# A change to a kernel

A Trainium2 kernel in raw Bass. Each change is traced through the code before it is run; then its result is given, and at the end why.

## The inputs

From the reference program:

~~~python
D_MODEL = 1024
BATCH = 1
SEQ = 512
DEPTH = 2
SSM_GROUP = 16
N_GROUPS = D_MODEL // SSM_GROUP
SSM_STATE = 64
N_HEADS = 16
HEAD_DIM = D_MODEL // N_HEADS
ATTN_DIM = N_HEADS * HEAD_DIM
D_FF = 4 * D_MODEL
Q_BLOCK = 128
N_A_LAYERS = DEPTH // 2
N_B_LAYERS = DEPTH - N_A_LAYERS
RMS_EPS = 1e-6
DT_MIN = 1e-3
DT_MAX = 1e-1
DEPTH_2 = 1
MEM_LEN = 256
DIFF_HEADS = 8
DIFF_HEAD_DIM = 64
DIFF_V_DIM = 2 * DIFF_HEAD_DIM
DIFF_QK_WIDTH = DIFF_HEADS * 2 * DIFF_HEAD_DIM
DIFF_WIDTH = DIFF_HEADS * DIFF_V_DIM
CONV_WIDTH = D_MODEL
CONV_K = 3
MEM_HEADS = 4
MEM_HEAD_DIM = 256
MEM_WIDTH = MEM_HEADS * MEM_HEAD_DIM
N_BRANCH = 3
D_FF_2 = 4 * D_MODEL
NORM_EPS = 1e-6
MASK_VALUE = -1e30
SPLIT_SIZES = (DIFF_QK_WIDTH, DIFF_QK_WIDTH, DIFF_WIDTH, 3 * CONV_WIDTH, MEM_WIDTH, N_BRANCH * D_MODEL)
SPLIT_POINTS = tuple(int(v) for v in np.cumsum(SPLIT_SIZES)[:-1])
PROJ_WIDTH = int(sum(SPLIT_SIZES))
_drawn_inputs = setup_inputs
def setup_inputs(seed=0):
    out = dict(first_inputs(seed))
    for name, value in second_inputs(seed + 1).items():
        if name != "x":
            out[name + "_2"] = value
    return out
def setup_inputs(seed=0):
    import zlib
    import numpy as np
    out = dict(_drawn_inputs(seed))
    spreads = {}
    factors = {'ssm_a_re': 64.0,
     'norm_mem_g_2': 8.0,
     'q_norm_g_2': 6.577,
     'k_norm_g_2': 6.163,
     'lam_k1_2': 2.997,
     'lam_q2_2': 24.141,
     'lam_k2_2': 64.0,
     'subln_g_2': 11.855,
     'mq_norm_g_2': 8.0,
     'mk_norm_g_2': 8.0,
     'norm_mlp_g_2': 3.802}
    for name, (base, spread) in spreads.items():
        noise = np.random.default_rng([zlib.crc32(name.encode()), seed]).standard_normal(out[name].shape)
        drawn = base * np.exp(spread * noise) if base else spread * noise
        out[name] = __import__('jax').numpy.asarray(drawn.astype(out[name].dtype))
    for name, factor in factors.items():
        out[name] = (out[name] * factor).astype(out[name].dtype)
    return out
~~~

## The kernel

This version passes the check below. Parts that the changes do not touch are left out, as marked.

~~~python
import math
from contextlib import ExitStack
import numpy as np
import concourse.bass as bass
from concourse import mybir
F32 = mybir.dt.float32
F32R = mybir.dt.float32r
BF16 = mybir.dt.bfloat16
ACT = mybir.ActivationFunctionType
ALU = mybir.AluOpType
AX = mybir.AxisListType
P = 128
D = 1024
L = 512
KC = D // P
# ... lines 16 to 37 left out
for _m in ("mlp1", "mlp2", "mlp3"):
    if _m == "mlp2":
        STAGES += [("fox_f", 1), ("fox_qkv", 24), ("fox_o", 8)]
    if _m == "mlp3":
        STAGES += [("dif_q", 8), ("dif_k", 8), ("dif_v", 8), ("conv", 24), ("dif_o", 16), ("conv_o", 16),
# ... lines 43 to 45 left out
FIRST, COUNT, NSLAB = {}, dict(STAGES), 0
for _n, _c in STAGES:
    FIRST[_n] = NSLAB
    NSLAB += _c
RAW = 4
MEM_SLABS, MEM_PAIRS, MEM_ROWS = 16, 8, 4
VECS = ["mlp0", "mix1", "kv", "mlp1", "final", "mix_2", "memg", "mlp_2", "cw0", "cw1", "cw2", "bg0", "bg1", "bg2"]
COLS = ["bf", "qg", "kg", "sub", "mq0", "mq1", "mk0", "mk1", "sgn"]
E_OFF = [P * n * (n + 1) // 2 for n in range(TB)]
PERS = [D, 256, 128]
LAM_INIT = 0.8 - 0.6 * math.exp(-0.3 * 0)
class Slab:
    def __init__(self, at, idx, it, body):
        self.at, self.idx, self.it, self.body = at, idx, it, body
    def done(self, d=0):
        n = self.at + d + 1
        return n if self.it is None else self.it * self.body + n
    def raw_full(self, d=0):
        n = 16 * ((self.at + d) // RAW + 1)
        return n if self.it is None else self.it * (16 * self.body // RAW) + n
    def chunk(self, per=1):
        n = self.idx // per
# ... lines 68 to 74 stand in the diff
    def up(self, sem, by=1):
        self.n[sem] = self.n.get(sem, 0) + by
        return self.now(sem)
    def now(self, sem, d=0):
        n = self.n.get(sem, 0) + d
        return n if self.it is None or not self.per.get(sem) else self.it * self.per[sem] + n
def loop(eng, cnt, times, per):
    before = {s: cnt.n.get(s, 0) for s in per}
    with eng.Fori(0, times) as it:
        cnt.it, cnt.per = it, per
        yield it
        cnt.it, cnt.per = None, {}
        for s, k in per.items():
            assert cnt.n.get(s, 0) - before[s] == k, (s, cnt.n.get(s, 0) - before[s], k)
            cnt.n[s] = before[s] + k * times
def slabs(eng, cnt, name, per, body=4, peel=0):
    first, count = FIRST[name], COUNT[name]
    if first + count == NSLAB:
        peel = count // body
    for s in range(min(peel * body, count)):
        yield Slab(first + s, s, None, 0)
    turns = count // body - peel
    if count % body or turns < 2:
        for s in range(peel * body, count):
            yield Slab(first + s, s, None, 0)
        return
    for it in loop(eng, cnt, turns, per):
        for s in range(body):
            yield Slab(first + peel * body + s, peel * body + s, it, body)
def two_blocks(nc, a):
    ctx = ExitStack()
    base = 16512
    KB = 1024
    def at(name, off, shape, dt=F32):
        return nc.alloc_sbuf_tensor_at(name, [P] + list(shape), dt, offset=base + off)
# ... lines 110 to 114 left out
    P1, P2, P3, P4 = (64 + 32 * i for i in range(4))
    XH, XL = at("x_hi", P1 * KB, [KC, L], F32R), at("x_lo", (P1 + 16) * KB, [KC, L], F32R)
    AH, AL = at("a_hi", P2 * KB, [KC, L], F32R), at("a_lo", (P2 + 16) * KB, [KC, L], F32R)
    QH, QL = at("q_hi", P3 * KB, [KC, L], F32R), at("q_lo", (P3 + 16) * KB, [KC, L], F32R)
    KH, KL = at("k_hi", P4 * KB, [KC, L], F32R), at("k_lo", (P4 + 16) * KB, [KC, L], F32R)
    VH2, VL2 = at("v2_hi", P2 * KB, [TB, D], F32R), at("v2_lo", (P2 + 16) * KB, [TB, D], F32R)
# ... lines 121 to 134 left out
    XQ, XQG = at("x_sq", P2 * KB, [KC, L]), at("x_gain_sq", (P2 + 16) * KB, [KC, L])
    MX = at("mem_x", P2 * KB, [KC, ML])
    KR, VR = at("mem_k_raw", (P2 + 8) * KB, [KC, ML]), at("mem_v_raw", (P2 + 16) * KB, [MB, D])
    M_E = at("mem_e", (P2 + 8) * KB, [TB, ML])
    M_PH, M_PL = at("mem_ph", (P2 + 16) * KB, [MB, L], F32R), at("mem_pl", (P2 + 20) * KB, [MB, L], F32R)
# ... lines 140 to 149 left out
    S = ss("ssm_s", G * NK * 4, [G, NK])
# ... lines 151 to 174 left out
    LT = at("lam_t", soL, [4, G])
    ZB = at("z_b", P1 * KB, [KC, L])
    so = 192 * KB
    lim = 229344 - base
    def sm(name, shape, dt=F32):
        nonlocal so
        n = int(np.prod(shape)) * 4
        n += -n % 32
        so += n
        assert so <= lim, (name, so, lim)
        return at(name, so - n, shape, dt)
    RB = sm("rms", [L])
    T, T2, SQ, ACC, PSQ = (sm(n, [L]) for n in ("t", "t2", "sq", "acc", "psq"))
    VAL = at("val", (P2 + 28) * KB, [L])
    ident = sm("ident", [P])
    onesr, bo64 = sm("ones", [P], F32R), sm("ones64", [P], F32R)
    onesd = onesr[:].bitcast(F32)
# ... lines 192 to 197 stand in the diff
    vec = {n: VECT[:, i, :] for i, n in enumerate(VECS)}
    col = {n: COLT[:, i:i + 1] for i, n in enumerate(COLS)}
    lamv = at("lam_v", (P4 + 31) * KB, [4 * HD])
    mx, sums, rs = sm("mx", [2, TB]), sm("sums", [2, TB]), sm("rs", [2, TB])
    lam2, nlam, epsc = sm("lam2", [2]), sm("nlam", [1]), sm("epsc", [len(PERS) + 1])
    vec["final_mix"] = sm("final_mix", [KC])[:]
    MBUF = (T, VAL, at("val2", (P2 + 24) * KB, [L]), at("val3", (P2 + 30) * KB, [L]))
    MG = [at(f"mem_gate{i}", (P2 + off) * KB, [L]) for i, off in enumerate((0, 2, 4, 6, 12, 14, 24, 30))]
    MRB = at("mem_rms", (P2 + 26) * KB, [ML])
    MSQ = at("mem_sq", (P2 + 27) * KB, [ML])
    MT2, KACC = at("mem_t", P2 * KB, [ML]), at("mem_acc", (P2 + 1) * KB, [ML])
    KSQ = at("mem_k_sq", (P2 + 2) * KB, [2 * ML])
    KEYR, KEYT = at("key_rms", (P2 + 28) * KB, [MB]), at("key_t", (P2 + 28) * KB + 32, [MB])
    SA = {}
    for tile, names in ((T2, "logdt are aim gain skip dt er zr"), (SQ, "th ph sin cos n den"),
                        (ACC, "t0 t1 wr wi s1 s2 s3 num"), (T, "w_si_r w_si_i skip_g rms_a root")):
        for i, n in enumerate(names.split()):
# ... lines 215 to 217 left out
    with ctx:
# ... lines 219 to 223 left out
        TRP = ctx.enter_context(nc.psum_tensor("tr", [P, 2 * 512], F32))
        TR = [TRP[:, 0:512], TRP[:, 512:1024], pb("tr2")]
        AUX = TR[2]
        MS = [SC[qb // 2][:, qb % 2 * ML:(qb % 2 + 1) * ML] for qb in range(TB)]
        MO = (SC[2], TR[2])
# ... lines 229 to 234 left out
        KEYM = TR[1][:, 0:MB * HD].rearrange("p (b c) -> p b c", b=MB)[:, :, 0]
        MB_OF = [TR[0], TR[1], TR[2], TR[2], SC[2], TR[2], SC[0], TR[0]]
        WB = (LIN[0], LIN[1], TR[0], TR[1], SC[2], TR[2], SC[0], SC[1])
# ... lines 238 to 241 left out
        s_used, s_evac = sem("slab_used"), sem("slab_evac")
        s_x, s_hid = sem("x_ready"), sem("hid_ready")
        s_t, s_h = sem("t_ready"), sem("h_ready")
        s_step, s_astep, s_pstep = sem("dve_step"), sem("act_step"), sem("pool_step")
        s_in = [sem(f"in{i}") for i in range(7)]
        s_out = sem("out_written")
        s_ss, s_ms, s_v, s_rt = sem("sumsq_ready"), sem("meansq_ready"), sem("var_ready"), sem("root_ready")
        s_sig, s_sq, s_tp = sem("sig_ready"), sem("square_ready"), sem("transposed")
        s_const = sem("consts_ready")
        s_sqh = sem("square_hi")
# ... lines 252 to 283 left out
        def _(sp):
# ... lines 285 to 339 left out
            def loads(first, last):
                with sp.Fori(first // RAW, last // RAW) as it:
# ... lines 342 to 344 left out
            def forget_rows(pair, par):
# ... lines 346 to 351 left out
                for r, (dst, src) in enumerate(((FQB, FPH), (FQB, FPL), (FKB, FNH), (FKB, FNL))):
                    sp.dma_start(dst[f + r:f + r + 1, par, :].bitcast(F32), src[h:h + 1, :].bitcast(F32)).then_inc(s_frow[par], 16)
            qkv0 = FIRST["fox_qkv"]
            first, last = (qkv0 + 6) // RAW * RAW, -(-(qkv0 + 30) // RAW) * RAW
            loads(RAW, first)
            for n in range(first, last):
# ... lines 358 to 371 left out
        def _(pe):
# ... lines 373 to 392 left out
            def mean_square(cols=L, wait=True):
                pe.wait_ge(s_ss, c.up(s_ss))
                nc.tensor.matmul(AUX[:, 0:cols], onesd, ACC[:, 0:cols], start=True, stop=True).then_inc(s_ms, 1)
# ... lines 396 to 399 left out
            def stage(name, xh, xl, cols=L, ready=None, norm=False, mid=None, mid_at=3):
                first = ready is not None
                second = None
                for sl in slabs(pe, c, name, {}, peel=int(first)):
                    if second is not None:
                        linear(sl, xh, xl, cols, second, None, 2)
                    else:
                        linear(sl, xh, xl, cols, mid if first else None, ready if first else None, mid_at)
                    second = mean_square if first and norm else None
                    first = False
# ... lines 410 to 432 left out
            for h in range(2):
                pe.wait_ge(s_usq, h + 1)
                for b in range(h * BATCHES // 2, (h + 1) * BATCHES // 2):
                    last = nc.tensor.matmul(AUX[:], bo16, USQ[:, b * GB:(b + 1) * GB, :].rearrange("p g k -> p (g k)"),
# ... lines 437 to 524 left out
            for part in (range(0, KC - 2), range(KC - 2, KC)):
                for i in range(2):
                    glu_part(Slab(FIRST["glu"] + i, i, None, 0), part)
# ... lines 528 to 544 left out
            def to_keys(name, xh, xl, cols=L, blocks=TB, first=None, behind=None):
                def turn(t, x_seen):
                    pe.wait_ge(s_x, x_seen)
                    for b in range(blocks):
                        last = nc.tensor.transpose(TR[0][:, b * P:(b + 1) * P], t[:, b * P:(b + 1) * P], ident[:])
                    last.then_inc(s_tp, 1)
                before = None
                for sl in slabs(pe, c, name, {s_x: 4}, peel=1):
# ... lines 553 to 555 left out
                    linear(sl, xh, xl, cols, mid if before else first)
# ... lines 557 to 576 left out
            def causal_transposes(E):
                for qb in (q for bank in BANKS for q in bank):
                    off = E_OFF[qb]
                    pe.wait_ge(s_p, c.up(s_p))
                    for kb in range(qb + 1):
                        bank, o, _ = prob_place(kb)
                        o += (qb - kb) * P
                        last = nc.tensor.transpose(TR[bank][:, o:o + P], E[:, off:off + P], ident[:])
# ... lines 585 to 602 left out
            def values_turn():
                for b in range(TB):
                    last = nc.tensor.transpose(TR[1][:, b * P:(b + 1) * P], T2[:, b * P:(b + 1) * P], ident[:])
                last.then_inc(s_tp, 1)
            qkv = [Slab(FIRST["fox_qkv"] + i, i, None, 0) for i in range(COUNT["fox_qkv"])]
            def probs_out(pair, par):
                out = TR[0]
# ... lines 610 to 624 left out
            early = [Slab(FIRST["fox_o"] + i, i, None, 0) for i in range(2)]
# ... lines 626 to 662 left out
                pe.wait_ge(s_sum, 2 * pair + 1)
                causal_transposes(F_E[1])
                if more:
                    linear(nxt[2], AH, AL)
                probs_out(pair, 1)
                pe.wait_ge(s_e, c.up(s_e, TB))
                if more:
                    fox_scores(2 * pair + 2)
                    pe.wait_ge(s_evac, nxt[2].done())
                    values_turn()
            c.up(s_x, HEADS)
            for sl in early:
                fox_o_part(sl, range(KC - 1, KC))
            for i in range(2, COUNT["fox_o"]):
                linear(Slab(FIRST["fox_o"] + i, i, None, 0), QH, QL)
            mlp("mlp2")
            def final_mean_squares():
# ... lines 680 to 692 stand in the diff
                    if n == 1:
                        mids[3] = final_mean_squares
                    if n == QK - 1:
                        before_last()
                    linear(Slab(FIRST["dif_q"] + n, n, None, 0), XH, XL, mid=mids, ready=None if n else ready)
                return {mean_at(QK - 1) % KC: qk_mean(QK - 1)}
            def mem_queries(before_last):
                def mean(i):
                    return {KC - 1: lambda: square_sums((TR[0], AUX)[i // 2 % 2], onesr, SQH, i % 2 == 0, i % 2 == 1)}
                for n in range(KC):
                    if n == KC - 1:
                        before_last()
                    linear(Slab(FIRST["mem_q"] + n, n, None, 0), XH, XL, mid=mean(n - 1) if n else None)
                return mean(KC - 1)
            def dif_scores(h, comp):
                rows = slice(HD * comp, HD * comp + HD)
                for bank in BANKS:
# ... lines 710 to 724 left out
            tail = to_keys("dif_v", XH, XL, first=tail, behind=second_scores)
            def head_mean_square():
                square_sums(AUX, onesr, HSQH)
            for h in range(DH):
                linear(Slab(FIRST["conv"] + 3 * h, 3 * h, None, 0), XH, XL, mid=head_mean_square if h else tail, mid_at=2 if h else 3)
                linear(Slab(FIRST["conv"] + 3 * h + 1, 3 * h + 1, None, 0), XH, XL)
# ... lines 731 to 736 left out
                linear(Slab(FIRST["conv"] + 3 * h + 2, 3 * h + 2, None, 0), XH, XL)
                pe.wait_ge(s_pl, c.up(s_pl, 3))
                causal_values(TR[0], VH2, VL2, D_PH, D_PL, slice(h * P, (h + 1) * P))
# ... lines 740 to 756 left out
            for mb in range(MB):
                last = nc.tensor.matmul(TR[1][:, mb * HD:(mb + 1) * HD], ACC[:, mb * P:(mb + 1) * P], onesd[:, 0:HD],
                                        start=(mb == 0), stop=(mb == MB - 1))
            last.then_inc(s_keym, 1)
            def key_means():
                pe.wait_ge(s_ksq, c.up(s_ksq))
                for j in range(2):
                    last = nc.tensor.matmul(AUX[:, 0:ML], onesd, KSQ[:, j * ML:(j + 1) * ML], start=(j == 0), stop=(j == 1))
# ... lines 765 to 784 left out
            def mem_gate(i, mid=None):
                linear(Slab(FIRST["mem_g"] + i, i, None, 0), XH, XL, mid=mid)
# ... lines 787 to 792 left out
            for h in range(MH):
# ... lines 794 to 798 left out
                for qb in range(TB):
                    pe.wait_ge(s_p, c.up(s_p))
                    for kb in range(MB):
                        last = nc.tensor.transpose(TR[kb][:, qb * P:(qb + 1) * P], M_E[:, qb, kb * P:(kb + 1) * P], ident[:])
# ... lines 803 to 820 left out
        def _(act):
            c = Counts()
            def split_hi(sl):
                if sl.at + 2 >= NSLAB: return
                b, r = (sl.at + 2) % 2, (sl.at + 2) % RAW
                act.wait_ge(s_raw[r], sl.raw_full(2))
                if sl.at >= 0:
                    act.wait_ge(s_used, sl.done())
                nc.scalar.activation(WH[:, b, :], raw[:, r, :], ACT.Copy).then_inc(s_hi, 1)
            def f32(ap):
                return ap.bitcast(F32)
            def hi(dst, src, scale=1.0):
                nc.scalar.activation(dst, src, ACT.Copy, scale=scale).then_inc(s_h, 1)
            def root(y, ms, per=D, ready=s_ms):
# ... lines 835 to 838 left out
            def root_and_half_square(y, ms, t, per):
                root(y, ms, per)
                act.wait_ge(s_rt, c.now(s_rt))
                nc.scalar.activation(t, y, ACT.Square, scale=0.5 ** 0.5).then_inc(s_rt, 1)
# ... lines 843 to 854 left out
            for h in range(2):
                g = slice(h * G // 2, (h + 1) * G // 2)
                nc.scalar.activation(USQ[:, g, :], U[:, g, :], ACT.Square).then_inc(s_usq, 1)
# ... lines 858 to 866 left out
            for first, x, y in ((0, XT, YT), (1, XTP, YTP)):
                if first:
# ... lines 869 to 872 left out
                j = slice(first, first + CH)
# ... lines 874 to 883 left out
            for half, src in ((slice(0, NS), BBr), (slice(NS, P), BBi)):
                nc.scalar.activation(B0[half], src[half], ACT.Copy).then_inc(s_b0, 1)
            mem_read(1)
            def inflow_weights(b):
# ... lines 888 to 890 left out
                for j in range(2):
                    nc.scalar.activation(WI[b % 2][:, 4 * j:4 * j + 4, :].rearrange("p g n -> p (g n)"), TR[j][:], ACT.Copy).then_inc(s_wi, 1)
# ... lines 893 to 920 left out
            def z_split(h):
                act.wait_ge(s_zb[h], 16)
                for k in range(h * KC // ZP, (h + 1) * KC // ZP):
                    hi(QH[:, k, :], ZB[:, k, :])
# ... lines 925 to 928 left out
            split_hi(Slab(-2, 0, None, 0))
            z_split(0)
            z_split(1)
            split_hi(Slab(-1, 0, None, 0))
# ... lines 933 to 940 left out
            for sl in slabs(act, c, "glu", {s_t: 2}, peel=1):
                split_hi(sl)
                if sl.idx % 2:
                    n = sl.chunk(2)
                    act.wait_ge(s_used, sl.done())
                    nc.scalar.activation(SQ[:].rearrange("p (b i j) -> p j i b", i=SI, j=CH),
                                         LIN[sl.at % 2][:].rearrange("p (j i b) -> p j i b", j=CH, i=SI), ACT.Sigmoid).then_inc(s_sig, 1)
                    act.wait_ge(s_t, c.up(s_t))
                    hi(row(XH, n), row(R, n), gain("mlp0", n))
            def mlp(name, next_gain, squares=False):
                buf = (AH, QH)
                for part in ("up0", "up1", "down0", "up2", "down1", "up3", "down2", "down3"):
                    q = int(part[-1])
                    up = part[:-1] == "up"
                    for sl in slabs(act, c, f"{name}.{part}", {s_t: 4} if up else {}, peel=int(part == "up0")):
                        split_hi(sl)
                        if part == "up0" and sl.idx == 0:
                            root(RB[:], AUX[:])
                        if up:
                            act.wait_ge(s_t, c.up(s_t))
                            hi(row(buf[q % 2], sl.chunk()), T2[:])
                        elif q == QUARTERS - 1 and next_gain:
                            act.wait_ge(s_evac, sl.done())
                            n = sl.chunk()
                            for g, dst in next_gain:
                                hi(row(dst, n), row(R, n), gain(g, n))
                            if squares:
                                nc.scalar.activation(row(XQ, n), row(R, n), ACT.Square).then_inc(s_xq, 1)
                                nc.scalar.activation(row(XQG, n), row(R, n), ACT.Square, scale=gain("final", n)).then_inc(s_xq, 1)
            mlp("mlp1", (("mix1", XH), ("kv", AH)))
            def keys(name, dst, blocks=TB, behind=None):
                for sl in slabs(act, c, name, {s_tp: 4}, peel=int(behind is not None)):
                    split_hi(sl)
# ... lines 974 to 976 left out
                    hi(dst[:, 0:blocks, bass.ds(sl.chunk() * P, P)], TR[0][:, 0:blocks * P].rearrange("p (b d) -> p b d", b=blocks))
            split_hi(Slab(FIRST["fox_f"], 0, None, 0))
            root(RB[:], AUX[:])
            act.dma_start(lamv[:], a["lamv"]).then_inc(s_in[3], 16)
            hd = slice(0, HEADS)
            def fox_slab(j):
                return Slab(FIRST["fox_qkv"] + j, j, None, 0)
            def fox_q_hi(j):
                act.wait_ge(s_evac, fox_slab(j).done())
                for par in range(2):
                    hi(FQB[HALF[par], par, :], T[HALF[par], :])
                    nc.scalar.activation(FQA[HALF[par], par, :], T[HALF[par], :], ACT.Copy).then_inc(s_dup, 1)
            def fox_k_hi(j):
                act.wait_ge(s_evac, fox_slab(j).done())
                for par in range(2):
                    hi(FKA[HALF[par], par, :], T[HALF[par], :])
# ... lines 993 to 999 left out
            split_hi(fox_slab(0))
# ... lines 1001 to 1007 left out
            def causal_hi(dst):
                act.wait_ge(s_tp, c.up(s_tp))
                for bank, n in ((0, L), (1, L), (2, 2 * P)):
                    nc.scalar.activation(dst[:, bank * L:bank * L + n], TR[bank][:, 0:n], ACT.Copy).then_inc(s_ph, 1)
            FOLD = (SQ, PSQ)
            def fox_fold(par):
                act.wait_ge(s_o, c.up(s_o))
                nc.scalar.activation(FOLD[par][0:HD, :], TR[0][HD:P, :], ACT.Copy).then_inc(s_fold, 1)
# ... lines 1016 to 1018 left out
            def fox_v_hi(par):
                act.wait_ge(s_tp, c.up(s_tp))
                hi(FV[:, par].rearrange("p b h e -> p (b h) e")[:, :, 0:HD], TR[1][:].rearrange("p (n d) -> p n d", d=HD))
            fox_q_hi(0)
            split_hi(fox_slab(1))
            fox_k_hi(1)
            split_hi(fox_slab(2))
            causal_exps(F_E[0])
            fox_v_hi(0)
            for pair in range(HEADS // 2):
                more, j = pair + 1 < HEADS // 2, 3 * pair + 3
                if more:
                    split_hi(fox_slab(j))
# ... lines 1032 to 1034 left out
                if more:
                    fox_q_hi(j)
                    split_hi(fox_slab(j + 1))
# ... lines 1038 to 1041 left out
                if more:
                    split_hi(fox_slab(j + 2))
                fox_fold(1)
                fox_out(1, pair)
                if more:
                    causal_exps(F_E[0])
                    fox_v_hi((pair + 1) % 2)
            def residual_hi(name, g):
                for sl in slabs(act, c, name, {}):
                    split_hi(sl)
                    act.wait_ge(s_evac, sl.done())
                    hi(row(XH, sl.chunk()), row(R, sl.chunk()), gain(g, sl.chunk()))
            act.wait_ge(s_v, c.up(s_v))
            nc.scalar.activation(lam2[:], lam2[:], ACT.Exp).then_inc(s_rt, 1)
            c.up(s_rt)
            residual_hi("fox_o", "mlp1")
            act.wait_ge(s_gfm, 1)
            mlp("mlp2", (("final_mix", XH),), True)
# ... lines 1060 to 1089 stand in the diff
            keys("dif_v", VH2, behind=lambda: causal_exps(D_E[1], 1))
            def mem_queries(before_last):
                def group_his(g):
                    for i in range(2 * g, 2 * g + 2):
                        act.wait_ge(s_t, c.up(s_t))
                        hi(KH[:, i, :], MBUF[i % 4][:])
                for n in range(KC):
                    if n == KC - 1:
                        before_last()
                    if n % 2:
                        act.wait_ge(s_ms, c.up(s_ms))
                    elif n:
                        root_and_half_square(ACC[:], (TR[0], AUX)[(n // 2 - 1) % 2][:], T2[:], 2 * P)
                    split_hi(Slab(FIRST["mem_q"] + n, n, None, 0))
                    act.wait_ge(s_evac, FIRST["mem_q"] + n + 1)
                    squares(MBUF[n % 4])
                    if n and n % 2 == 0:
                        group_his(n // 2 - 1)
                root_and_half_square(ACC[:], AUX[:], T2[:], 2 * P)
                group_his(KC // 2 - 1)
            def dif_out(n):
                act.wait_ge(s_t, c.up(s_t))
                hi(QH[:, n, :], T[:])
            for h in range(DH):
                conv = [Slab(FIRST["conv"] + 3 * h + i, 3 * h + i, None, 0) for i in range(3)]
                if h:
                    causal_exps(D_E[1], 1)
                    root_and_half_square(ACC[:], AUX[:], T2[:], 2 * HD)
                    dif_out(h - 1)
                split_hi(conv[0])
                split_hi(conv[1])
# ... lines 1121 to 1123 left out
                split_hi(conv[2])
                act.wait_ge(s_t, c.up(s_t))
                hi(KH[:, h, :], CY[:, h, :])
                act.wait_ge(s_o, c.up(s_o))
                nc.scalar.activation(T[:], TR[0][:], ACT.Copy).then_inc(s_oh, 1)
                nc.scalar.activation(HSQH[:], TR[0][:], ACT.Square).then_inc(s_sqh, 1)
                nc.scalar.activation(SQ[:], TR[0][:], ACT.Square).then_inc(s_sqh, 1)
            root_and_half_square(ACC[:], AUX[:], T2[:], 2 * HD)
# ... lines 1132 to 1144 left out
            def mixed(name, b):
                for sl in slabs(act, c, name, {s_mg: 2}, peel=1):
                    split_hi(sl)
                    if sl.idx % 2 == 0:
                        act.wait_ge(s_evac, sl.done())
                        nc.scalar.activation(SQ[:], T[:], ACT.Sigmoid, bias=gain(b, sl.chunk(2))).then_inc(s_sig, 1)
# ... lines 1151 to 1155 left out
            root(MRB[:], AUX[:, 0:ML])
# ... lines 1157 to 1160 left out
            def conv_out():
                act.wait_ge(s_krt, 1)
                for sl in slabs(act, c, "conv_o", {s_mg: 2, s_kt: 1, s_km: 1, s_kn: 1}):
                    split_hi(sl)
                    h = sl.chunk(4)
                    if sl.idx % 2 == 0:
                        act.wait_ge(s_evac, sl.done())
                        nc.scalar.activation(SQ[:], T[:], ACT.Sigmoid, bias=gain("bg1", sl.chunk(2))).then_inc(s_sig, 1)
                    else:
                        c.up(s_mg)
                    if sl.idx % 4 == 0:
                        act.wait_ge(s_kt, c.up(s_kt))
                        nc.scalar.activation(KSQ[:], heads(KR, h), ACT.Square).then_inc(s_ksq, 1)
# ... lines 1174 to 1177 left out
                    if sl.idx % 4 == 2:
                        act.wait_ge(s_km, c.up(s_km))
                        nc.scalar.activation(KACC[:], AUX[:, 0:ML], ACT.Abs_reciprocal_sqrt, bias=epsc[:, 1:2]).then_inc(s_kroot, 1)
# ... lines 1181 to 1191 left out
            for h in range(MH):
                split_hi(Slab(FIRST["mem_g"] + 2 * h, 2 * h, None, 0))
                act.wait_ge(s_tp, c.up(s_tp))
                for kb in range(MB):
                    nc.scalar.activation(M_PH[:, kb, :], TR[kb][:], ACT.Copy).then_inc(s_ph, 1)
                if h + 1 < MH:
                    mem_exps()
                split_hi(Slab(FIRST["mem_g"] + 2 * h + 1, 2 * h + 1, None, 0))
# ... lines 1200 to 1205 left out
            for n in range(KC):
                split_hi(Slab(FIRST["mem_o"] + n, n, None, 0))
                act.wait_ge(s_mg, c.up(s_mg))
                hi(QH[:, n, :], M[:, n, :])
# ... lines 1210 to 1212 left out
        def _(dve):
# ... lines 1214 to 1218 left out
            def f32(ap):
                return ap.bitcast(F32)
            def split_lo(sl):
                if sl.at + 2 >= NSLAB: return
                b, r = (sl.at + 2) % 2, (sl.at + 2) % RAW
                dve.wait_ge(s_hi, sl.done(2))
                TT(WL[:, b, :], raw[:, r, :], f32(WH[:, b, :]), ALU.subtract).then_inc(s_lo, 1)
            def lo(dst, src, h, ready, scale=1.0):
                dve.wait_ge(s_h, c.up(s_h))
                STT(out=dst, in0=src, scalar=scale, in1=f32(h), op0=ALU.mult, op1=ALU.subtract).then_inc(ready, 1)
# ... lines 1229 to 1261 left out
            after(TT(SA["ph"], SA["ph"], SA["n"], ALU.subtract))
# ... lines 1263 to 1282 left out
            after(TT(A_["s2"], A_["t0"], A_["t1"], ALU.subtract))
# ... lines 1284 to 1286 left out
            for n in (1, 2, 4):
# ... lines 1288 to 1294 left out
                after(TT(dr, dr, t, ALU.subtract))
# ... lines 1296 to 1304 left out
            for _ in range(SI.bit_length() - 1):
# ... lines 1306 to 1308 left out
                TT(W_SI[0], SA["t0"], SA["t1"], ALU.subtract)
# ... lines 1310 to 1313 left out
            for out, f0, f1, op in ((BBr, fr, fi, ALU.subtract), (BBi, fi, fr, ALU.add)):
# ... lines 1315 to 1321 left out
            nc.vector.tensor_reduce(SA["var"], AUX[:].rearrange("p (g k) -> p k g", k=NK), axis=AX.X, op=ALU.add).then_inc(s_v, 1)
# ... lines 1323 to 1365 left out
            for first, last in zip(PARTS, PARTS[1:]):
                g = slice(first, last)
# ... lines 1368 to 1371 left out
            split_lo(Slab(-2, 0, None, 0))
            for k in range(KC):
                if k == KC // 2:
                    split_lo(Slab(-1, 0, None, 0))
                lo(QL[:, k, :], ZB[:, k, :], QH[:, k, :], s_x)
            dve.wait_ge(s_in[1], 16)
            for sl in slabs(dve, c, "glu", {s_sig: 2, s_t: 2, s_h: 2, s_x: 2}, peel=1):
                if sl.idx % 2 == 0:
# ... lines 1380 to 1382 left out
                    split_lo(sl)
                else:
# ... lines 1385 to 1387 left out
                    TT(T[:], VAL[:], SQ[:], ALU.mult).then_inc(s_evac, 1)
                    dve.wait_ge(s_evac, sl.done())
                    TT(row(R, n), row(R, n), T[:], ALU.add).then_inc(s_t, 1)
                    split_lo(sl)
                    dve.wait_ge(s_t, c.up(s_t))
                    lo(row(XL, n), row(R, n), row(XH, n), s_x, gain("mlp0", n))
            def mlp(name, next_gain):
                hid = ((AH, AL), (QH, QL))
                for part in ("up0", "up1", "down0", "up2", "down1", "up3", "down2", "down3"):
# ... lines 1397 to 1399 left out
                    for sl in slabs(dve, c, f"{name}.{part}", {s_t: 4, s_h: 4, s_hid: 4} if up else {s_h: 4 * len(next_gain), s_x: 4 * len(next_gain)} if last else {}, peel=int(part == "up0")):
                        dve.wait_ge(s_used, sl.done())
                        n = sl.chunk()
                        if up:
                            first = part == "up0" and sl.idx == 0
                            if first:
                                split_lo(sl)
                                inv_rms(RB[:], AUX[:])
# ... lines 1408 to 1410 left out
                            if not first:
                                split_lo(sl)
                            dve.wait_ge(s_t, c.up(s_t))
                            h, l = hid[q % 2]
                            lo(row(l, n), T2[:], row(h, n), s_hid)
                        else:
                            dve.wait_ge(s_evac, sl.done(-1))
                            TT(row(R, n), row(R, n), LIN[sl.at % 2][:], ALU.add).then_inc(s_evac, 1)
                            split_lo(sl)
                            if last and next_gain:
                                dve.wait_ge(s_evac, sl.done())
                                for g, h, l in next_gain:
                                    lo(row(l, n), row(R, n), row(h, n), s_x, gain(g, n))
                dve.wait_ge(s_evac, FIRST[name + ".down3"] + KC)
            mlp("mlp1", (("mix1", XH, XL), ("kv", AH, AL)))
            def keys(name, rb, h, l, cols=L, blocks=TB, behind=None):
                for sl in slabs(dve, c, name, {s_h: 4, s_x: 4}, peel=int(behind is not None)):
                    dve.wait_ge(s_used, sl.done())
                    TT((T, T2)[sl.idx % 2][:, 0:cols], LIN[sl.at % 2][:, 0:cols], rb, ALU.mult).then_inc(s_evac, 1)
                    split_lo(sl)
# ... lines 1431 to 1433 left out
                    lo(l[:, 0:blocks, s], TR[0][:, 0:cols].rearrange("p (b d) -> p b d", b=blocks), h[:, 0:blocks, s], s_x)
            split_lo(Slab(FIRST["fox_f"], 0, None, 0))
            inv_rms(RB[:], AUX[:])
            def fox_evac(j, scale):
                sl = Slab(FIRST["fox_qkv"] + j, j, None, 0)
# ... lines 1439 to 1442 left out
            def fox_q_lo():
                for par in range(2):
                    lo(FQA[HALF[1 - par], par, :], T[HALF[par], :], FQB[HALF[par], par, :], s_qk)
                c.up(s_dup, 2)
            def fox_k_lo():
                for par in range(2):
                    lo(FKB[HALF[par], par, :], T[HALF[par], :], FKA[HALF[par], par, :], s_qk)
                c.up(s_dup, 2)
            def fox_weights(j):
                split_lo(Slab(FIRST["fox_qkv"] + j, j, None, 0))
            def fox_value(j):
                sl = Slab(FIRST["fox_qkv"] + j, j, None, 0)
# ... lines 1455 to 1457 left out
                split_lo(sl)
            f_slab = Slab(FIRST["fox_f"], 0, None, 0)
# ... lines 1460 to 1469 left out
            after(STT(out=FS[hd, :], in0=FZ[hd, :], scalar=0.0, in1=FT[hd, :], op0=ALU.min, op1=ALU.subtract))
            after(nc.vector.tensor_tensor_scan(out=FT[hd, :], data0=ONES16[hd, :], data1=FS[hd, :], initial=0.0,
                                               op0=ALU.mult, op1=ALU.subtract))
            after(nc.vector.tensor_copy(FNH, FT[hd, :]))
            after(TT(FNL, FT[hd, :], f32(FNH), ALU.subtract))
# ... lines 1475 to 1490 left out
            def causal_lo(h, l):
                for bank, n in ((0, L), (1, L), (2, 2 * P)):
                    dve.wait_ge(s_ph, c.up(s_ph))
                    s = slice(bank * L, bank * L + n)
                    TT(l[:, s], TR[bank][:, 0:n], f32(h[:, s]), ALU.subtract).then_inc(s_pl, 1)
# ... lines 1496 to 1501 left out
            FOLD = (SQ, PSQ)
            def fox_sum(par):
                dve.wait_ge(s_fold, c.up(s_fold))
                dve.wait_ge(s_x, c.now(s_x))
                TT(ACC[HALF[par], :], TR[0][0:HD, :], FOLD[par][0:HD, :], ALU.add).then_inc(s_sum, 1)
            def fox_out(par, ch):
                dve.wait_ge(s_oh, c.up(s_oh))
                TT(QL[HALF[par], ch, :], ACC[HALF[par], :], f32(QH[HALF[par], ch, :]), ALU.subtract).then_inc(s_x, 1)
                c.up(s_x)
            def fox_v_lo(par):
                v = FV[:, par].rearrange("p b h e -> p (b h) e")
                lo(v[:, :, HD:P], TR[1][:].rearrange("p (n d) -> p n d", d=HD), v[:, :, 0:HD], s_vt)
# ... lines 1514 to 1542 left out
            def residual(name, g):
                for sl in slabs(dve, c, name, {s_h: 4, s_x: 4}):
# ... lines 1545 to 1547 left out
                    split_lo(sl)
                    dve.wait_ge(s_evac, sl.done())
                    lo(row(XL, n), row(R, n), row(XH, n), s_x, gain(g, n))
# ... lines 1551 to 1566 left out
            after(TT(nlam[:], lam2[:, 1:2], lam2[:, 0:1], ALU.subtract))
# ... lines 1568 to 1572 left out
            STT(out=SQ[:], in0=ACC[:], scalar=EPS, in1=PSQ[:], op0=ALU.mult, op1=ALU.add).then_inc(s_xcomb, 1)
            split_lo(Slab(FIRST["dif_q"], 0, None, 0))
            inv_root(RB[:], AUX[:], T2[:], EPS * EPS)
            resid_root = c.up(s_rt)
            def norm_resid(n):
                STT(out=R[:, n, :], in0=R[:, n, :], scalar=gain("final", n), in1=PSQ[:], op0=ALU.mult, op1=ALU.mult).then_inc(s_rnorm, 1)
            def query_evac(slab, buf):
                dve.wait_ge(s_used, slab + 1)
                split_read()
                TT(buf[:], LIN[slab % 2][:], RB[:], ALU.mult).then_inc(s_evac, 1)
            def query_norm(ms, bufs, gains, per, slab):
                minus_inv_rms(ACC[:], ms[:], L, per)
                dve.wait_ge(s_evac, slab + 1)
                for b, g in zip(bufs, gains):
                    STT(out=b[:], in0=b[:], scalar=col[g], in1=ACC[:], op0=ALU.mult, op1=ALU.mult).then_inc(s_t, 1)
                    c.up(s_t)
            def query_keys(before_last):
                first = FIRST["dif_q"]
                def qk_norm(i):
                    query_norm((AUX, TR[0])[i % 2], [MBUF[i % 4]], ["qg" if i < KC else "kg"], D, first + i)
# ... lines 1593 to 1612 stand in the diff
            def behind_first_values():
                causal_max(1)
                dve.wait_ge(s_rt, resid_root)
                refine(PSQ[:], TR[1][:], ACC[:], EPS)
            keys("dif_v", RB[:], VH2, VL2, behind=behind_first_values)
            def dif_probs():
                dve.wait_ge(s_e, c.up(s_e, 2 * TB))
                after(nc.vector.reciprocal(rs[:], sums[:]))
                after(TS(rs[:, 1, :], rs[:, 1, :], nlam[:], None, ALU.mult))
                for qb in (q for bank in BANKS for q in bank):
                    s = slice(E_OFF[qb], E_OFF[qb] + (qb + 1) * P)
                    after(TS(D_E[0][:, s], D_E[0][:, s], rs[:, 0, qb:qb + 1], None, ALU.mult))
                    STT(out=D_E[0][:, s], in0=D_E[1][:, s], scalar=rs[:, 1, qb:qb + 1], in1=D_E[0][:, s],
                        op0=ALU.mult, op1=ALU.add).then_inc(s_p, 1)
            def dif_norm():
                minus_inv_rms(ACC[:], AUX[:], L, 2 * HD)
                dve.wait_ge(s_oh, c.up(s_oh))
                STT(out=T[:], in0=T[:], scalar=col["sub"], in1=ACC[:], op0=ALU.mult, op1=ALU.mult).then_inc(s_t, 1)
                c.up(s_t)
            def dif_lo(n):
                lo(QL[:, n, :], T[:], QH[:, n, :], s_x)
            for h in range(DH):
                conv = [Slab(FIRST["conv"] + 3 * h + i, 3 * h + i, None, 0) for i in range(3)]
# ... lines 1636 to 1642 left out
                split_lo(conv[0])
# ... lines 1644 to 1648 left out
                split_lo(conv[1])
# ... lines 1650 to 1659 left out
                split_lo(conv[2])
# ... lines 1661 to 1663 left out
                lo(KL[:, h, :], y, KH[:, h, :], s_x)
            dif_norm()
            dif_lo(DH - 1)
            def mixed(name, first=False):
                per = {s_sig: 2, s_mg: 2}
                for sl in slabs(dve, c, name, per):
                    dve.wait_ge(s_used, sl.done())
                    if sl.idx % 2 == 0:
                        split_read()
                        TT(T[:], LIN[sl.at % 2][:], RB[:], ALU.mult).then_inc(s_evac, 1)
                        split_lo(sl)
# ... lines 1675 to 1677 left out
                    if first:
                        TT(row(M, n), LIN[sl.at % 2][:], SQ[:], ALU.mult).then_inc(s_evac, 1)
                        split_lo(sl)
# ... lines 1681 to 1683 left out
                    TT(T2[:], LIN[sl.at % 2][:], SQ[:], ALU.mult).then_inc(s_evac, 1)
                    split_lo(sl)
# ... lines 1686 to 1688 left out
            mixed("dif_o", first=True)
            inv_rms(MRB[:], AUX[:, 0:ML], ML)
# ... lines 1691 to 1696 left out
            def conv_out():
                for sl in slabs(dve, c, "conv_o", {s_sig: 2, s_mg: 2, s_kroot: 1, s_khi: 1, s_vhi: 2, s_step: 3}):
# ... lines 1699 to 1703 left out
                    else:
                        dve.wait_ge(s_sig, c.up(s_sig))
                        TT(T2[:], LIN[sl.at % 2][:], SQ[:], ALU.mult).then_inc(s_evac, 1)
                    split_lo(sl)
# ... lines 1708 to 1713 left out
                    if sl.idx % 4 == 1:
                        for mb in range(MB):
                            v = bass.ds(h * 2 * P, 2 * P) if not isinstance(h, int) else slice(2 * h * P, 2 * (h + 1) * P)
                            dve.wait_ge(s_vhi, c.up(s_vhi))
                            STT(out=MVL[:, mb, v], in0=VR[:, mb, v], scalar=KEYR[:, mb:mb + 1], in1=f32(MVH[:, mb, v]),
                                op0=ALU.mult, op1=ALU.subtract).then_inc(s_mkv, 1)
                    if sl.idx % 4 == 2:
                        dve.wait_ge(s_kroot, c.up(s_kroot))
                        after(STT(out=MT2[:], in0=KACC[:], scalar=0.5, in1=KACC[:], op0=ALU.mult, op1=ALU.mult))
                        after(STT(out=MT2[:], in0=AUX[:, 0:ML], scalar=EPS * 2 * P / D, in1=MT2[:], op0=ALU.add, op1=ALU.mult))
# ... lines 1724 to 1728 left out
                    if sl.idx % 4 == 3:
                        dve.wait_ge(s_khi, c.up(s_khi))
                        TT(heads(MKL, h), heads(KR, h), f32(heads(MKH, h)), ALU.subtract).then_inc(s_mkv, 2)
# ... lines 1732 to 1739 left out
            def mem_gate(i):
                sl = Slab(FIRST["mem_g"] + i, i, None, 0)
                dve.wait_ge(s_used, sl.done())
                TT(MG[i][:], LIN[sl.at % 2][:], RB[:], ALU.mult).then_inc(s_evac, 1)
                split_lo(sl)
# ... lines 1745 to 1749 left out
            def mem_queries(before_last, after_last):
                first = FIRST["mem_q"]
                def group_norm(g):
                    query_norm((TR[0], AUX)[g % 2], [MBUF[2 * g % 4], MBUF[2 * g % 4 + 1]], ["mq0", "mq1"], 2 * P, first + 2 * g + 1)
                def group_los(g):
                    for i in range(2 * g, 2 * g + 2):
                        lo(KL[:, i, :], MBUF[i % 4][:], KH[:, i, :], s_x)
                for n in range(KC):
                    if n == KC - 1:
                        before_last()
                    query_evac(first + n, MBUF[n % 4])
                    if n and n % 2 == 0:
                        group_norm(n // 2 - 1)
                    split_lo(Slab(first + n, n, None, 0))
# ... lines 1764 to 1769 left out
            for h in range(MH):
# ... lines 1771 to 1775 left out
                for kb in range(MB):
                    dve.wait_ge(s_ph, c.up(s_ph))
                    i = TT(M_PL[:, kb, :], TR[kb][:], f32(M_PH[:, kb, :]), ALU.subtract)
                i.then_inc(s_pl, 1)
                mem_gate(2 * h + 1)
                for j in range(2):
                    dve.wait_ge(s_oh, c.up(s_oh))
                    TT(KL[:, 2 * h + j, :], MO[j][:], f32(KH[:, 2 * h + j, :]), ALU.subtract).then_inc(s_x, 1)
                    c.up(s_x)
            for n in range(KC):
                sl = Slab(FIRST["mem_o"] + n, n, None, 0)
# ... lines 1787 to 1791 left out
                split_lo(sl)
# ... lines 1793 to 1796 left out
                lo(QL[:, n, :], M[:, n, :], QH[:, n, :], s_x)
# ... lines 1798 to 1801 left out
        def _(pool):
# ... lines 1803 to 1825 left out
            after(g_.tensor_copy(bo64[:], ones_build[:, 1, :]))
# ... lines 1827 to 1860 left out
            def square_sum(src, n, cols=L, sq=PSQ):
                if isinstance(n, int) and n == 0:
                    after(g_.tensor_tensor(ACC[:, 0:cols], src, src, ALU.mult))
                else:
                    after(g_.tensor_tensor(sq[:, 0:cols], src, src, ALU.mult))
# ... lines 1866 to 1871 left out
                for n in range(KC):
                    pool.wait_ge(s_evac, FIRST[stage] + n + 1)
                    square_sum(R[:, n, :], n)
                pool.sem_inc(s_ss, 1)
            for t in (FQB, FKB):
                after(g_.memset(t[:].bitcast(F32), 0.0))
            for par in range(2):
                for t in (FQB, FKB):
                    after(g_.memset(t[FROW[par]:FROW[par] + 4, par, :].bitcast(F32), 1.0))
            pool.sem_inc(s_pad, 1)
            residual_squares("mlp1.down3")
            residual_squares("fox_o")
            for n in range(1, KC):
                pool.wait_ge(s_xq, 2 * (n + 1))
                for total, squares in ((PSQ, XQG), (ACC, XQ)):
                    after(g_.tensor_tensor(total[:], squares[:, 0, :] if n == 1 else total[:], squares[:, n, :], ALU.add))
            pool.sem_inc(s_xsum, 1)
# ... lines 1889 to 1896 stand in the diff
            for n in range(KC):
                square_sum(MX[:, n, :], n, ML, MSQ)
            pool.sem_inc(s_ss, 1)
            for n in range(COUNT["mem_q"]):
                square_lo(SQH)
            residual_squares("merge_o")
TWO_PI = (6.28125, float(np.float32(0.0019350051879882812)), float(np.float32(2 * math.pi - 6.28125 - 0.0019350051879882812)))
def kernel(**inputs):
    import concourse.bacc as bacc
    from concourse.bass_utils import run_bass_kernel_spmd
    x = {k: np.asarray(v) for k, v in inputs.items()}
    nc = bacc.Bacc("TRN2", target_bir_lowering=False, num_devices=1)
    def cols(w):
        return w.reshape(KC, P, -1, P).transpose(2, 1, 0, 3).reshape(-1, P, D)
    def weave(*parts):
        return np.stack(parts, axis=1).reshape(-1, P, D)
    def mlp(w1, w2):
        up, down = cols(w1), [cols(w2[q * D:(q + 1) * D]) for q in range(QUARTERS)]
# ... lines 1915 to 1943 left out
    sign = np.ones(P, np.float32)
# ... lines 1945 to 1974 left out
~~~

## The check

Each version is built for the chip and then run in the instruction-level simulator with its race detector on. The run must end, and the outputs must be finite and agree with the reference within bounds. A version can fail by a data race, a semaphore race, a deadlock, NaN or inf, wrong values, a read of memory that it has not written, or a refusal by the build. The simulator fills memory that was never written with NaN and refuses most reads of bytes that still belong to an earlier tile. The race detector takes semaphore waits and drains, with what follows from them, as order. Queue order serves between TensorE's matmuls and transposes, except in the row-tile case below; on another engine it does not order a compute instruction's write after an earlier compute instruction's read, whatever the distance. It also counts as data races, when nothing orders them, two engines on one PSUM bank and 32-partition quadrant, reads included; two matmuls from different row tiles of one tiling mode into one bank and quadrant; and two Pool instructions in which different Q7 cores both read or both write the same 16 partitions, the cores being counted from each operand's start partition. A wait on an engine's compute instruction covers its earlier compute instructions. Most reads of SBUF or PSUM bytes last written under another tensor's name are refused, padding included.

## Change 1, to the kernel above

~~~diff
--- before.py
+++ after.py
@@ -68,7 +68,7 @@
         return n if self.it is None else self.it * (self.body // per) + n
 QK = 16
 def mean_at(i):
-    return max(KC * (i + 1) + KC - 1, 2 * KC + KC - 1 + 7 * i)
+    return (2 * KC + 5, 3 * KC + 2)[i] if i < 2 else KC * (i + 1) + KC - 1
 class Counts:
     def __init__(self):
         self.n, self.it, self.per = {}, None, {}
@@ -192,6 +192,8 @@
     ones_build = RB[:, P:3 * P].rearrange("p (i n) -> p i n", i=2)
     bo16 = PSQ[:, 0:P]
     SQL = at("sq_lo", 198 * KB, [L], F32R)
+    SQ2, SQL2 = at("sq_b", (P2 + 8) * KB, [L]), at("sq_lo_b", (P2 + 8) * KB, [L], F32R)
+    SQH2 = at("sq_hi_b", (P2 + 6) * KB, [L], F32R)
     SQH, HSQH = at("sq_hi", (P2 + 4) * KB, [L], F32R), at("head_sq_hi", 58 * KB, [L], F32R)
     maskw = sm("mask_w", [L // 2])[:].bitcast(BF16)
     VECT, COLT = sm("vecs", [len(VECS), KC]), sm("cols", [len(COLS)])
@@ -680,13 +682,13 @@
                 pe.wait_ge(s_xcomb, 1)
                 nc.tensor.matmul(AUX[:], onesd, SQ[:], start=True, stop=True).then_inc(s_ms, 1)
                 nc.tensor.matmul(TR[1][:], onesd, ACC[:], start=True, stop=True).then_inc(s_ms, 1)
-            def square_sums(out, ones, hi, start=True, stop=True):
+            def square_sums(out, ones, hi, start=True, stop=True, lo=SQL):
                 pe.wait_ge(s_sqh, c.up(s_sqh, 2))
                 nc.tensor.matmul(out[:], ones[:], hi[:], start=start, stop=False)
                 pe.wait_ge(s_sq, c.up(s_sq))
-                nc.tensor.matmul(out[:], ones[:], SQL[:], start=False, stop=stop).then_inc(s_ms, 1)
+                nc.tensor.matmul(out[:], ones[:], lo[:], start=False, stop=stop).then_inc(s_ms, 1)
             def qk_mean(i):
-                return lambda: square_sums((AUX, TR[0])[i % 2], bo64, SQH)
+                return lambda: square_sums((AUX, TR[0])[i % 2], bo64, (SQH, SQH2)[i % 2], lo=(SQL, SQL2)[i % 2])
             def query_keys(ready, before_last):
                 for n in range(QK):
                     mids = {mean_at(i) % KC: qk_mean(i) for i in range(QK) if mean_at(i) // KC == n}
@@ -1060,30 +1062,34 @@
             split_hi(Slab(FIRST["dif_q"], 0, None, 0))
             root(RB[:], AUX[:], None)
             root(PSQ[:], TR[1][:])
-            def squares(src):
-                nc.scalar.activation(SQH[:], src[:], ACT.Square).then_inc(s_sqh, 1)
-                nc.scalar.activation(SQ[:], src[:], ACT.Square).then_inc(s_sqh, 1)
+            def squares(src, i=0):
+                nc.scalar.activation((SQH, SQH2)[i][:], src[:], ACT.Square).then_inc(s_sqh, 1)
+                nc.scalar.activation((SQ, SQ2)[i][:], src[:], ACT.Square).then_inc(s_sqh, 1)
+            def qk_squares(i):
+                act.wait_ge(s_evac, FIRST["dif_q"] + i + 1)
+                squares(MBUF[i % 4], i % 2)
             def qk_root(i):
                 root_and_half_square(ACC[:], (AUX, TR[0])[i % 2][:], T2[:], D)
             def qk_hi(i):
                 act.wait_ge(s_t, c.up(s_t))
                 hi((QH if i < KC else KH)[:, i % KC, :], MBUF[i % 4][:])
             def query_keys(before_last):
-                for n in range(1, QK):
+                split_hi(Slab(FIRST["dif_q"] + 1, 1, None, 0))
+                qk_squares(0)
+                qk_squares(1)
+                qk_root(0)
+                qk_squares(2)
+                split_hi(Slab(FIRST["dif_q"] + 2, 2, None, 0))
+                qk_hi(0)
+                qk_root(1)
+                qk_hi(1)
+                for n in range(3, QK):
                     if n == QK - 1:
                         before_last()
-                    means = [i for i in range(QK) if mean_at(i) // KC == n]
-                    for i in means:
-                        qk_root(i)
-                        if i == means[-1]:
-                            split_hi(Slab(FIRST["dif_q"] + n, n, None, 0))
-                        act.wait_ge(s_evac, FIRST["dif_q"] + i + 2)
-                        squares(MBUF[(i + 1) % 4])
-                        qk_hi(i)
-                    if n == 1:
-                        split_hi(Slab(FIRST["dif_q"] + n, n, None, 0))
-                        act.wait_ge(s_evac, FIRST["dif_q"] + 1)
-                        squares(MBUF[0])
+                    qk_root(n - 1)
+                    qk_squares(n)
+                    split_hi(Slab(FIRST["dif_q"] + n, n, None, 0))
+                    qk_hi(n - 1)
                 qk_root(QK - 1)
                 qk_hi(QK - 1)
             query_keys(lambda: causal_exps(D_E[0], 0))
@@ -1593,20 +1599,29 @@
                 def qk_lo(i):
                     h, l = (QH, QL) if i < KC else (KH, KL)
                     lo(l[:, i % KC, :], MBUF[i % 4][:], h[:, i % KC, :], s_x)
-                for n in range(1, QK):
+                def qk_square_lo(i):
+                    dve.wait_ge(s_sqh, 2 * (i + 1))
+                    TT((SQL, SQL2)[i % 2][:], (SQ, SQ2)[i % 2][:], f32((SQH, SQH2)[i % 2][:]), ALU.subtract).then_inc(s_sq, 1)
+                query_evac(first, MBUF[0])
+                query_evac(first + 1, MBUF[1])
+                qk_square_lo(0)
+                qk_square_lo(1)
+                split_lo(Slab(first + 1, 1, None, 0))
+                query_evac(first + 2, MBUF[2])
+                qk_norm(0)
+                qk_square_lo(2)
+                split_lo(Slab(first + 2, 2, None, 0))
+                qk_lo(0)
+                qk_norm(1)
+                for n in range(3, QK):
                     if n == QK - 1:
                         before_last()
-                    if n == 1:
-                        query_evac(first, MBUF[0])
                     query_evac(first + n, MBUF[n % 4])
-                    means = [i for i in range(QK) if mean_at(i) // KC == n]
-                    for i in means:
-                        qk_norm(i)
-                        if i == means[0]:
-                            split_lo(Slab(first + n, n, None, 0))
-                        qk_lo(i)
-                    if n == 1:
-                        split_lo(Slab(first + n, n, None, 0))
+                    qk_lo(n - 2)
+                    qk_norm(n - 1)
+                    qk_square_lo(n)
+                    split_lo(Slab(first + n, n, None, 0))
+                qk_lo(QK - 2)
                 qk_norm(QK - 1)
                 qk_lo(QK - 1)
             query_keys(causal_max)
@@ -1889,8 +1904,7 @@
             def square_lo(hi):
                 pool.wait_ge(s_sqh, c.up(s_sqh, 2))
                 g_.tensor_tensor(SQL[:], SQ[:], hi[:].bitcast(F32), ALU.subtract).then_inc(s_sq, 1)
-            for n in range(QK):
-                square_lo(SQH)
+            c.up(s_sqh, 2 * QK)
             for h in range(DH):
                 square_lo(HSQH)
             pool.wait_ge(s_memin, 16)
~~~

### Trace

1. The hunks in order.
- `mean_at(i)`: new places for the mean matmuls on TensorE.
- New SBUF names: `SQ2` (F32) and `SQL2` (F32R), both at (P2+8) KB; `SQH2` at (P2+6) KB.
- `square_sums` takes `lo`; `qk_mean(i)` picks `SQH/SQH2`, `SQL/SQL2` by `i % 2`; banks `AUX`, `TR[0]` as before.
- ScalarE `squares` gets an index; `query_keys` is reordered; touches `s_evac`, `s_sqh`, `s_t`, `s_rt`, `s_ms`.
- VectorE gains `qk_square_lo` (waits `s_sqh`, increments `s_sq`); `query_keys` is reordered.
- Pool loses 16 `square_lo(SQH)` and counts `c.up(s_sqh, 32)`.

2. `mean_at`, KC = 8. i=0: 21, slab 2, position 5. i=1: 26, slab 3, position 2. i=2: 31, slab 3, position 7. i=3: 39, slab 4. i=14: 127, slab 15. i=15: 135, position 7, returned as the tail. All 16 means are issued, in order of i; the positions within slab 3 differ, so neither key overwrites the other.

3. Addresses. P2 = 96. `SQH` 100–102 KB, `SQH2` 102–104, `SQ2`/`SQL2` 104–106. `SQ` = 192+2+2+2 = 198 KB, where `SQL` also sits. `XQ` covers 96–112 KB, so `SQH2` is `XQ` row 3 and `SQ2` is row 4. Pool's last read of `XQ` precedes `s_xsum`; ScalarE's `root(RB...)` waits `s_ms` from `final_mean_squares`, behind `s_xcomb`. The VectorE wait on `s_xsum` is in left-out lines 1568 to 1572. `VH2` covers 96–112 KB and is written later by ScalarE itself, after `s_tp` from TensorE, which follows the tail mean. `MBUF` lies at 194, 120, 124, 126 KB: no overlap.

4. Names. ScalarE writes `sq_b`, VectorE reads `sq_b` and writes `sq_lo_b` in place, TensorE reads `sq_lo_b`; `sq_hi_b` is written by ScalarE before both readers. Each read finds its own name. A VectorE `TT` with an F32R output already appears in `split_lo`; both SBUF inputs start at partition 0. Legal.

5. Counts. `s_sqh`: 2 per `qk_squares`, i = 0..15, total 32. ScalarE is the sole incrementer, and no earlier `squares` call is printed, so `2 * (i + 1)` matches: 2, 4, …, 32. Pool's next wait is 34, the first head's pair. `s_sq`: VectorE gives 1..16, Pool then 17 on. Could Pool's 17th be taken for a VectorE one? Pool waits `s_sqh` ≥ 34, issued by ScalarE after `qk_root(15)`, which waits mean 15, which waited `s_sq` ≥ 16. Closed. `s_t`, `s_h`, `s_ms`: 16 each, in order of i on both sides.

6. Deadlock, first trips. `linear` is left out; slab s needs the halves made by the split calls of slab s−2. TensorE slab 2 position 5 needs `s_sqh` 2 and `s_sq` 1: ScalarE `qk_squares(0)` needs evac 0, VectorE `qk_square_lo(0)` follows evac 1; neither needs slab 2. `split_hi(1)` needs slab 1 used; `split_lo(1)` follows it; slab 3's weights are thus ready. `qk_root(0)` needs mean 0; `qk_squares(2)` needs `query_evac(first+2)`, which needs slab 2 only. Slab 3: mean 1 needs `s_sq` 2, early. Mean 2 needs `qk_square_lo(2)`, after `qk_norm(0)`, which needs ScalarE's root 0. Available. ScalarE then runs `split_hi(2)`, `qk_hi(0)`, `qk_root(1)` (mean 1), `qk_hi(1)` (`qk_norm(1)`). No cycle.

7. Deadlock, middle and last. Trip n=8: ScalarE `qk_root(7)` needs mean 7, slab 8 position 7, which needs `qk_square_lo(7)` of trip 7. `qk_squares(8)` needs evac 8, first in VectorE's trip. `qk_lo(6)` needs `qk_hi(6)`, last of ScalarE's trip 7, which needs `qk_norm(6)` of trip 7. `qk_square_lo(8)` feeds mean 8 in slab 9, whose weights came in trip 7. Trip 15: `before_last` stands at the head on all three engines; `qk_lo(13)` is now behind it, and scores for head 0 need only chunks 0 and 8. The TensorE `s_x` wait there is left out. After the loop: `qk_lo(14)`, `qk_norm(15)`, `qk_lo(15)` meet their `hi`. No hang is seen.

8. Reuse of the square buffers. `qk_squares(2)` overwrites `SQH`/`SQ`, read by mean 0: `qk_root(0)` waits `s_ms` first. `qk_squares(3)` overwrites `SQH2`/`SQ2` after `qk_root(2)`, whose wait on mean 2 covers mean 1. `qk_squares(n)` follows `qk_root(n-1)` likewise. `qk_squares(0)` overwrites `SQ`, read by `final_mean_squares`, behind `root(RB)` and `root(PSQ)`. All closed by `s_ms`.

9. `MBUF` reuse. `query_evac(first+n)` overwrites `MBUF[n % 4]`, read by ScalarE's `qk_hi(n-4)`: `qk_lo(n-4)` waited `s_h` in trip n−2. VectorE's own read in `qk_lo(n-4)` is also ordered by a chain: `qk_norm(n-3)` increments `s_t` later, and `qk_lo(n-3)` waits on the `hi` behind it, in trip n−1. For n=4: `qk_lo(0)`, `qk_norm(1)`, `qk_hi(1)`, `qk_lo(1)` in trip 3. Ordered. `qk_norm(i)` scales `MBUF` in place after the root, which follows mean i and so the squares.

10. PSUM banks. Mean 2 writes `AUX`, read by `qk_root(0)` and `qk_norm(0)`. It waits `s_sqh` ≥ 6 (after root 0) before its first matmul, but `s_sq` ≥ 3 only before the second. The first matmul, `start=True`, writes `AUX` after `s_sqh` alone. Is `qk_norm(0)`'s read of `AUX` before `s_sqh` = 6? ScalarE order: `qk_root(0)`, `qk_squares(2)`. `qk_squares(2)` waits `s_evac` for evac 2, which VectorE issues before `qk_norm(0)`. `qk_hi(0)`, the wait on `s_t`, comes after `qk_squares(2)`. Through TensorE's weights: slab 3's `WL` comes from `split_lo(1)`, before `qk_norm(0)`. If `linear` waits for slab 4's low half only in slab 4, nothing orders it. `minus_inv_rms(ACC[:], ms[:], L, per)` takes `ms` = `AUX`; its body is left out, but the printed sibling at `conv_out` refines by reading `AUX` on VectorE after the root. In the old order `squares(MBUF[2])` came after `qk_hi(0)`, which closed this. Now TensorE's write to `AUX` at slab 3 position 7 and VectorE's read of `AUX` have no wait between them. The Trainium skill, "PSUM — Partial Sum Buffer", states that two engines on one bank and quadrant collide.

11. Later means. Mean 3 on `TR[0]` waits `qk_squares(3)`, after `qk_hi(1)`, after `qk_norm(1)`. Mean n waits `qk_squares(n)`, after `qk_hi(n-2)`. Closed. One other route for mean 2: `linear` may wait `s_evac` for slab 1 before reusing `LIN`, and that evac also precedes `qk_norm(0)`; it does not help. Mean 0 against `inv_root` on `AUX`: evac 0 follows it. Mean 1 alone on `TR[0]`.

12. `ACC`/`T2`. `qk_root(1)` follows `qk_hi(0)`, so `qk_norm(0)` is done. `qk_root(2)` follows `qk_hi(1)`; `qk_root(n-1)` follows `qk_hi(n-2)`. `qk_root(0)` writes `T2`, used by `inv_root`, behind evac 0. Ordered.

13. Weighing. Counts, names, space and liveness close. One pair stays open on the printed lines: the first matmul of mean 2 into `AUX`, guarded by `s_sqh` ≥ 6 only, against VectorE's read of `AUX` in `qk_norm(0)`. Order is judged by waits, so it is reported whatever the timing. The forecast is a data race on the `AUX` bank; it would pass only if a left-out wait in `linear` covered `split_lo(2)` within slab 3.

Verdict before the run: it fails with a data race (chance of passing: 12 in 100).

### Result

The version failed with a data race.

~~~text
PsumBankConflict: PSUM bank conflict (core 0): PE WRITE(tr2) and the earlier DVE READ(tr2) both use PSUM bank 7, partitions 0-31, and nothing orders them: the earlier instruction is DVE instruction #1157 and engine PE is only synchronized with DVE instructions through #1156.
Prior Instruction I-15918 : DVE TensorScalarPtr wait:S[root_ready]>=12 out=[dt.float32@t2_133_set:[[512, 128], [1, 512]]] in=[dt.float32@tr2_set:[[512, 128], [1, 512]], 0.000001, dt.float32@t2_133_set:[[512, 128], [1, 512]]] op0=AluOpType.add reverse0=False op1=AluOpType.mult reverse1=False apply_transpose=False is_tensor_scalar_addr=False is_scalar_tensor_tensor=True is_tensor_tensor_scan=False negate_second_output=False  update:S[dve_step]++1
Current Instruction I-5307 :  PE Matmult wait:S[square_hi]>=6 out=[dt.float32@tr2_set:[[512, 128], [1, 512]]] in=[dt.float32r@sq_hi_145_set:[[512, 128], [1, 512]], dt.float32r@ones64_140_set:[[128, 128], [1, 128]]] start_tensor_calc=True stop_tensor_calc=False tile_size=(128, 128) tile_position=(0, 0) 
~~~

## Trying a fix

Step 10 found it: the PE write to `tr2` at `square_hi>=6` is mean 2's first matmul, and DVE instruction #1157 is `qk_norm(0)` still refining from `AUX`. ScalarE's `qk_squares(2)` must follow `qk_hi(0)`, whose `s_t` wait covers that read, as every later trip already does.

~~~diff
--- before.py
+++ after.py
@@ -1079,7 +1079,7 @@
                 qk_squares(1)
                 qk_root(0)
-                qk_squares(2)
                 split_hi(Slab(FIRST["dif_q"] + 2, 2, None, 0))
                 qk_hi(0)
+                qk_squares(2)
                 qk_root(1)
                 qk_hi(1)
~~~

With `s_sqh` 6 behind `qk_hi(0)`, the matmul's wait covers `qk_norm(0)`. No count changes. `qk_norm(0)` precedes `qk_square_lo(2)` on VectorE, so the later squares close no cycle. What remains is anything the first message hid: chiefly the left-out `s_x` wait before the first scores, since `qk_lo(13)` now stands behind `before_last`. That risk is moderate. Chance of passing: 79 in 100.

The patched version passed the check.

The run confirms that `qk_squares(2)` behind `qk_hi(0)` closes the conflict and that nothing else fails; it was not run on a chip. The patch cures the fault. The message prints the read of `tr2` itself; that it stands in `qk_norm(0)` is inferred, because the body of `minus_inv_rms` is left out. Given up is the overlap of chunk 2's squaring with `qk_norm(0)`. `split_hi` need not go ahead of `qk_squares(2)` too: `qk_hi(0)` alone could; untested. Nor must `qk_squares(2)` itself move: `qk_square_lo(2)` follows `qk_norm(0)` on VectorE, so the `s_sq` wait placed before the first matmul would cover the read as well.

## Why change 1 failed

The rule comes from the check and from the Trainium skill, "PSUM — Partial Sum Buffer": two engines on one bank and quadrant need an order. Here a wait on TensorE at or before the group's first matmul has to supply it. In the passing kernel `qk_hi(0)` stood before `squares(MBUF[2])`.

A chip would be harmed if the two overlapped: the same page reports a collision error and wrong read data, and an early matmul would overwrite mean 0.

The trace in hindsight. Step 10 decided it, and steps 11 and 13 hold with it.

Step 10 rested on left-out lines twice: the body of `minus_inv_rms`, inferred from `conv_out`, and the waits in `linear`. The result settles both: VectorE does read that bank after the root, and no wait in `linear` covers the read, which closes step 13's doubt.

Steps 3, 6 and 7 also leaned on left-out waits (`s_xsum`, `linear`, `s_x`). The patched version keeps those lines and the order on VectorE and TensorE, and moves only `qk_squares(2)` on ScalarE. Its pass settles them for the simulator, the place of `qk_lo(13)` behind `before_last` included.

To carry over. When a reorder moves a consumer's wait behind the increment that releases a matmul, list the waits that stand before the first matmul of the accumulation group, not the last. Check that together, directly or through other engines' waits, they cover the last ScalarE and VectorE accesses to that PSUM bank and quadrant.
